# A change to a kernel

A Trainium2 kernel in Tile. Each change is traced through the code before it is run; then its result is given, and at the end why.

## The inputs

From the reference program:

~~~python
D_MODEL = 1024
BATCH = 1
SEQ = 1024
DEPTH = 1
PLE_DIM = 256
MIX_WIDTH = D_MODEL
ATTN_WIDTH = MIX_WIDTH // 2
SGU_WIDTH = MIX_WIDTH - ATTN_WIDTH
HEAD_DIM = 64
N_ATTN_HEADS = ATTN_WIDTH // HEAD_DIM
N_SGU_GROUPS = 4
SGU_GROUP_DIM = SGU_WIDTH // N_SGU_GROUPS
SGU_CHUNK = 128
DILATION_PAIRS = ((128, 1), (512, 4), (2048, 16))
QBLK = 128
D_FF = ((8 * D_MODEL + 3 * 256 - 1) // (3 * 256)) * 256
PROJ_COLS = 3 * ATTN_WIDTH + 2 * SGU_WIDTH
EPS = 1e-6
NEG = -1e30
kernel_name = "hybrid_dilated_attn_gmlp_block"
_drawn_inputs = setup_inputs
def setup_inputs(seed: int = 0) -> dict:
    key = jax.random.key(seed)
    ks = jax.random.split(key, 20)
    f32 = jnp.float32
    def nrm(k, shape, scale):
        return jax.random.normal(k, shape, f32) * scale
    def gain(k, shape):
        return 1.0 + 0.05 * jax.random.normal(k, shape, f32)
    L = DEPTH
    return {
        "x": jax.random.normal(ks[0], (BATCH, SEQ, D_MODEL), f32),
        "p": jax.random.normal(ks[1], (DEPTH, BATCH, SEQ, PLE_DIM), f32),
        "ln_pre_mix": gain(ks[2], (L, D_MODEL)),
        "w_in": nrm(ks[3], (L, D_MODEL, PROJ_COLS), D_MODEL ** -0.5),
        "sgu_ln_g": gain(ks[4], (L, SGU_GROUP_DIM)),
        "sgu_ln_b": nrm(ks[5], (L, SGU_GROUP_DIM), 0.02),
        "w_spatial": nrm(ks[6], (L, N_SGU_GROUPS, SGU_CHUNK, SGU_CHUNK), SGU_CHUNK ** -0.5),
        "b_spatial": gain(ks[7], (L, N_SGU_GROUPS, SGU_CHUNK)),
        "attn_out_norm": gain(ks[8], (L, ATTN_WIDTH)),
        "sgu_out_norm": gain(ks[9], (L, SGU_WIDTH)),
        "w_out": nrm(ks[10], (L, MIX_WIDTH, D_MODEL), MIX_WIDTH ** -0.5),
        "ln_post_mix": gain(ks[11], (L, D_MODEL)),
        "ln_pre_ffn": gain(ks[12], (L, D_MODEL)),
        "w_gate_up": nrm(ks[13], (L, D_MODEL, 2 * D_FF), D_MODEL ** -0.5),
        "w_down": nrm(ks[14], (L, D_FF, D_MODEL), D_FF ** -0.5),
        "ln_post_ffn": gain(ks[15], (L, D_MODEL)),
        "w_pe_gate": nrm(ks[16], (L, D_MODEL, D_MODEL), D_MODEL ** -0.5),
        "b_pe_gate": nrm(ks[17], (L, D_MODEL), 0.02),
        "w_pe_proj": nrm(ks[18], (L, PLE_DIM, D_MODEL), PLE_DIM ** -0.5),
    }
def setup_inputs(seed=0):
    import zlib
    import numpy as np
    out = dict(_drawn_inputs(seed))
    spreads = {}
    factors = {'sgu_ln_g': 15.116, 'sgu_ln_b': 30.38, 'b_pe_gate': 29.152, 'b_spatial': 4.555}
    for name, (base, spread) in spreads.items():
        noise = np.random.default_rng([zlib.crc32(name.encode()), seed]).standard_normal(out[name].shape)
        drawn = base * np.exp(spread * noise) if base else spread * noise
        out[name] = __import__('jax').numpy.asarray(drawn.astype(out[name].dtype))
    for name, factor in factors.items():
        out[name] = (out[name] * factor).astype(out[name].dtype)
    return out
~~~

## The kernel

This version passes the check below. Lines that stand in the diff are not repeated here, as marked.

~~~python
# ... lines 1 to 3 stand in the diff
import concourse.tile as tile
from concourse import mybir
from concourse._compat import with_exitstack
F32 = mybir.dt.float32
F32R = mybir.dt.float32r
AF = mybir.ActivationFunctionType
ALU = mybir.AluOpType
PSUM = bass.MemoryType.PSUM
P = 128
S = 1024
D = 1024
NT = S // P
KT = D // P
H = 8
HD = 64
AW = 512
FF = 2816
PLE = 256
# ... lines 22 to 36 stand in the diff
        uid[0] += 1
        return f"{s}_{uid[0]}"
    def B(dt=F32, shape=(P, 2048)):
        return blk.tile(list(shape), dt, tag="b", name=nm("b"))
    def M(dt=F32, shape=(P, 1024)):
# ... lines 42 to 54 stand in the diff
        nc.vector.tensor_tensor(out=lo, in0=x, in1=f32(hi), op=ALU.subtract)
    def rows(w, k0, nk, c0, ncol):
        return w[k0 * P : (k0 + nk) * P, c0 : c0 + ncol].rearrange("(k p) n -> p k n", p=P)
    w_in, w_out, w_gu, w_dn = (a[n][0] for n in ("w_in", "w_out", "w_gate_up", "w_down"))
    w_pg, w_pp = a["w_pe_gate"][0], a["w_pe_proj"][0]
    def piece_a(w, c0, kk):
        return (4, [(rows(w, 4 * kk, 4, c0, 512), slice(0, 512))])
    def piece_2(w, c0, c1):
# ... lines 63 to 74 stand in the diff
        if g > 0:
# ... lines 76 to 105 stand in the diff
        nc.sync.dma_start(tile_ap, src.partition_broadcast(P))
    def rstd_from(ssq, n, count):
        r = T1(n)
        nc.gpsimd.tensor_scalar(
            out=r, in0=ssq, scalar1=1.0 / count, scalar2=EPS, op0=ALU.mult, op1=ALU.add
        )
        r2 = T1(n)
        nc.gpsimd.tensor_tensor(out=r2, in0=r, in1=mhalf[:, :n], op=ALU.pow)
        return r2
    def sumsq(x, junk):
        acc = T1()
        nc.scalar.activation(junk, x, AF.Square, accum_out=acc)
        return acc
    def norm_apply(dst, x, rstd, g):
        nc.vector.scalar_tensor_tensor(
            out=dst, in0=x, scalar=rstd, in1=g, op0=ALU.mult, op1=ALU.mult
        )
    def transpose_split(src, dst):
        for kk in range(src.shape[1] // 512):
            ps = PB((P, 4, P))
# ... lines 126 to 131 stand in the diff
    def mm3(ps, l, r, first, last):
# ... lines 133 to 214 stand in the diff
                op0=ALU.subtract, op1=ALU.mult,
# ... lines 216 to 494 stand in the diff
    dist = row + (S - P) - col
    count = sum(
# ... lines 497 to 506 stand in the diff
        'w_down', 'ln_post_ffn', 'w_pe_gate', 'b_pe_gate', 'w_pe_proj']
def kernel(**inputs):
    import concourse.bacc as bacc
    from concourse.bass_utils import run_bass_kernel_spmd
    nc = bacc.Bacc("TRN2", target_bir_lowering=False, num_devices=1, dynamic_dma_scratch_size=1024)
    arrays, aps = {}, {}
    given = {n: np.ascontiguousarray(inputs[n]) for n in _INS}
    given.update(shape_constants())
    for name, v in given.items():
        arrays[f"in_{name}"] = v
        aps[name] = nc.dram_tensor(f"in_{name}", v.shape, mybir.dt.from_np(v.dtype), kind="ExternalInput").ap()
    out = nc.dram_tensor("out_0", (1, S, D), F32, kind="ExternalOutput").ap()
    with tile.TileContext(nc) as tc:
        hybrid_block(tc, aps, out)
    r = run_bass_kernel_spmd(nc, [arrays], core_ids=[0])
    return r.results[0]["out_0"]
~~~

## The check

Each version is built for the chip and then run in the instruction-level simulator with its race detector on. The run must end, and the outputs must be finite and agree with the reference within bounds. A version can fail by a data race, a semaphore race, a deadlock, NaN or inf, wrong values, a read of memory that it has not written, or a refusal by the build. The simulator fills memory that was never written with NaN and refuses most reads of bytes that still belong to an earlier tile. Tile gives a tile its slot at its first write; tiles of one tag take their slots in the order in which the code first writes them, while other ready work may be reordered; a deadlock over slots is found when the kernel is built. The race detector takes semaphore waits and drains, with what follows from them, as order. Queue order serves between TensorE's matmuls and transposes, except in the row-tile case below; on another engine it does not order a compute instruction's write after an earlier compute instruction's read, whatever the distance. It also counts as data races, when nothing orders them, two engines on one PSUM bank and 32-partition quadrant, reads included; two matmuls from different row tiles of one tiling mode into one bank and quadrant; and two Pool instructions in which different Q7 cores both read or both write the same 16 partitions, the cores being counted from each operand's start partition. A wait on an engine's compute instruction covers its earlier compute instructions. Most reads of SBUF or PSUM bytes last written under another tensor's name are refused, padding included.

## Change 1, to the kernel above

~~~diff
--- before.py
+++ after.py
@@ -1,3 +1,4 @@
+import heapq
 from contextlib import ExitStack
 import numpy as np
 import concourse.bass as bass
@@ -22,15 +23,35 @@
 EPS = 1e-6
 NEG = -1e30
 DILATIONS = ((128, 1), (512, 4), (2048, 16))
+class Weave:
+    def __init__(self):
+        self.now, self.seq, self.heap = 0.0, 0, []
+    def add(self, us):
+        self.now += us
+    def go(self, gen, after=0.0):
+        self.seq += 1
+        heapq.heappush(self.heap, (self.now + after, self.seq, gen))
+    def pump(self):
+        while self.heap and self.heap[0][0] <= self.now:
+            _, _, gen = heapq.heappop(self.heap)
+            wait = next(gen, None)
+            if wait is not None:
+                self.go(gen, wait)
+    def tick(self, us):
+        self.now += us
+        self.pump()
+    def need(self, ready):
+        while not ready():
+            self.now = max(self.now, self.heap[0][0])
+            self.pump()
 @with_exitstack
 def hybrid_block(ctx: ExitStack, tc, a, out):
     nc = tc.nc
-    blk = ctx.enter_context(tc.tile_pool(name="blk", bufs=21))
-    mid = ctx.enter_context(tc.tile_pool(name="mid", bufs=6))
-    sml = ctx.enter_context(tc.tile_pool(name="sml", bufs=4))
-    gpool = ctx.enter_context(tc.tile_pool(name="gpool", bufs=3))
+    blk = ctx.enter_context(tc.tile_pool(name="blk", bufs=18))
+    mid = ctx.enter_context(tc.tile_pool(name="mid", bufs=13))
+    sml = ctx.enter_context(tc.tile_pool(name="sml", bufs=9))
     cst = ctx.enter_context(tc.tile_pool(name="cst", bufs=1))
-    tiny = ctx.enter_context(tc.tile_pool(name="tiny", bufs=8))
+    tiny = ctx.enter_context(tc.tile_pool(name="tiny", bufs=24))
     psp = ctx.enter_context(tc.tile_pool(name="psp", bufs=8, space=PSUM))
     uid = [0]
     def nm(s):
@@ -42,13 +63,11 @@
         return mid.tile(list(shape), dt, tag="m", name=nm("m"))
     def SM(dt=F32, shape=(P, 512)):
         return sml.tile(list(shape), dt, tag="s", name=nm("s"))
-    def G(src):
-        g = gpool.tile([P, 1024], F32, tag="g", name=nm("g"))
-        return g
     def PB(shape=(P, 512)):
         return psp.tile(list(shape), F32, tag="p", name=nm("p"))
     def T1(n=1):
         return tiny.tile([P, 8], F32, tag="t", name=nm("t"))[:, :n]
+    W = Weave()
     def f32(ap):
         return ap.bitcast(F32)
     def split_lo(lo, x, hi):
@@ -63,12 +82,12 @@
         return (8, [(rows(w, 0, 8, c0, P), slice(0, P)), (rows(w, 0, 8, c1, P), slice(P, 2 * P))])
     def piece_r(w, k0):
         return (2, [(rows(w, k0, 2, 0, 1024), slice(0, 1024))])
+    NG = FF // P // 2
     pieces = []
-    for c0 in (2048, 1536, 1024):
+    for c0 in (1024, 2048, 1536):
         pieces += [piece_a(w_in, c0, kk) for kk in range(2)]
     pieces += [piece_2(w_in, p * P, AW + p * P) for p in range(4)]
-    pieces += [piece_a(w_out, nh * 512, kk) for nh in range(2) for kk in range(2)]
-    NG = FF // P // 2
+    pieces += [piece_a(w_out, nh * 512, kk) for kk in (1, 0) for nh in range(2)]
     for g in range(NG + 1):
         if g < NG:
             pieces += [piece_2(w_gu, n * P, FF + n * P) for n in (2 * g, 2 * g + 1)]
@@ -76,30 +95,41 @@
             pieces.append(piece_r(w_dn, 2 * (g - 1)))
     pieces.append(piece_r(w_pp, 0))
     pieces += [piece_a(w_pg, nh * 512, kk) for nh in range(2) for kk in range(2)]
-    ready = []
-    nextp = [0]
-    def load_piece():
-        k, parts = pieces[nextp[0]]
-        nextp[0] += 1
-        w = 2048 // k
-        raw, hi, lo = B(), B(F32R), B(F32R)
-        rv = raw.rearrange("p (k n) -> p k n", k=k)
-        for src, cols in parts:
-            nc.sync.dma_start(rv[:, :, cols], src)
-        for c in range(2):
-            cs = slice(1024 * c, 1024 * (c + 1))
-            nc.scalar.copy(hi[:, cs], raw[:, cs])
-            split_lo(lo[:, cs], raw[:, cs], hi[:, cs])
-        ready.append(tuple(t.rearrange("p (k n) -> p k n", k=k) for t in (hi, lo)))
-    def ahead(n):
-        while nextp[0] < len(pieces) and len(ready) < n:
-            load_piece()
-    def take(n=1, look=2):
-        ahead(n + look)
-        got = [ready.pop(0) for _ in range(n)]
-        return got if n > 1 else got[0]
+    class Stream:
+        def __init__(self):
+            self.loaded, self.taken, self.ready = 0, 0, {}
+        def load(self, delay=8.0):
+            i = self.loaded
+            self.loaded += 1
+            k, parts = pieces[i]
+            raw = B()
+            rv = raw.rearrange("p (k n) -> p k n", k=k)
+            for src, cols in parts:
+                nc.sync.dma_start(rv[:, :, cols], src)
+            W.go(self.split(i, raw, k), delay)
+        def split(self, i, raw, k):
+            hi, lo = B(F32R), B(F32R)
+            for c in range(4):
+                cs = slice(512 * c, 512 * (c + 1))
+                nc.scalar.copy(hi[:, cs], raw[:, cs])
+                split_lo(lo[:, cs], raw[:, cs], hi[:, cs])
+                if c < 3:
+                    yield 1.0
+            self.ready[i] = tuple(t.rearrange("p (k n) -> p k n", k=k) for t in (hi, lo))
+        def ahead(self, n, delay=8.0):
+            while self.loaded < min(len(pieces), self.taken + n):
+                self.load(delay)
+        def take(self, n=1, look=1):
+            self.ahead(n + look)
+            got = []
+            for _ in range(n):
+                W.need(lambda: self.taken in self.ready)
+                got.append(self.ready.pop(self.taken))
+                self.taken += 1
+            return got if n > 1 else got[0]
+    stream = Stream()
     ident = cst.tile([P, P], F32, name="ident")
-    stat = cst.tile([P, 64], F32, name="stat")
+    fold = cst.tile([P, HD], F32, name="fold")
     mhalf = cst.tile([P, 8], F32, name="mhalf")
     nc.vector.memset(mhalf, -0.5)
     def bcast(tile_ap, src):
@@ -126,6 +156,7 @@
             for j in range(4):
                 c = (4 * kk + j) * P
                 nc.tensor.transpose(ps[:, j, :], src[:, c : c + P], ident)
+            W.add(0.43)
             hi, lo = dst(kk)
             nc.scalar.copy(hi, ps)
             split_lo(lo, ps, hi)
@@ -133,82 +164,114 @@
         nc.tensor.matmul(ps, l[0], r[0], start=first, stop=False)
         nc.tensor.matmul(ps, l[0], r[1], start=False, stop=False)
         nc.tensor.matmul(ps, l[1], r[0], start=False, stop=last)
+    def gemm(ps, terms):
+        for i, (l, r) in enumerate(terms):
+            mm3(ps, l, r, i == 0, i == len(terms) - 1)
+            W.add(0.648)
+            if i % 4 == 3 and i < len(terms) - 1:
+                W.pump()
     class Feat:
         def __init__(self):
-            self.t = {}
+            self.t, self.done = {}, set()
         def tiles(self, half, kk):
             if (half, kk) not in self.t:
                 self.t[half, kk] = tuple(B(F32R, (P, 4, 512)) for _ in range(2))
             return self.t[half, kk]
-        def dst(self, t):
+        def fill(self, t, src):
             c = (t % 4) * P
-            return lambda kk: tuple(x[:, :, c : c + P] for x in self.tiles(t // 4, kk))
+            transpose_split(src, lambda kk: tuple(x[:, :, c : c + P] for x in self.tiles(t // 4, kk)))
+            self.done.add(t)
+        def need(self, *ts):
+            W.need(lambda: all(t in self.done for t in ts))
         def tok(self, t, k):
             c = (t % 4) * P
             return tuple(x[:, k % 4, c : c + P] for x in self.tiles(t // 4, k // 4))
         def wide(self, half, k):
             return tuple(x[:, k % 4, :] for x in self.tiles(half, k // 4))
+    def tok_terms(feat, t, wp):
+        return [
+            (feat.tok(t, k), (wp[k // 4][0][:, k % 4, :], wp[k // 4][1][:, k % 4, :]))
+            for k in range(KT)
+        ]
+    def feat_terms(feat, half, wp, c):
+        return [((wp[0][:, k, c], wp[1][:, k, c]), feat.wide(half, k)) for k in range(KT)]
     x = a["x"][0]
-    g_pre = G(None)
-    nc.sync.dma_start(ident, a["c_ident"])
-    bcast(g_pre, a["ln_pre_mix"][0])
     aT = Feat()
-    def x_tile(t):
-        xt = M()
-        nc.sync.dma_start(xt, x[t * P : (t + 1) * P, :])
+    g_pre = M()
+    xts = {}
+    def x_load(t):
+        xts[t] = M()
+        nc.sync.dma_start(xts[t], x[t * P : (t + 1) * P, :])
+    def x_chain(t):
+        xt = xts.pop(t)
         xn = M()
         rstd = rstd_from(sumsq(xt, xn), 1, D)
         norm_apply(xn, xt, rstd, g_pre)
-        transpose_split(xn, aT.dst(t))
+        yield 3.0
+        aT.fill(t, xn)
+    x_load(0)
+    nc.sync.dma_start(ident, a["c_ident"])
+    bcast(g_pre, a["ln_pre_mix"][0])
+    stream.load(3.0)
+    x_load(1)
+    stream.load(6.0)
+    for t in range(2, 5):
+        x_load(t)
+    for t in range(NT):
+        if t < 5:
+            W.go(x_chain(t), 0.0 if t < 2 else 4.0 * (t - 1))
     lng = cst.tile([P, P], F32, name="lng")
     lnb = cst.tile([P, P], F32, name="lnb")
     bsp = cst.tile([P, 4], F32, name="bsp")
     wsp = cst.tile([P, 4, P], F32, name="wsp")
     wmT = cst.tile([P, 4, P], F32, name="wmT")
+    brow = cst.tile([4, P], F32, name="brow")
+    nc.sync.dma_start(fold, a["c_fold"])
+    bcast(lng, a["sgu_ln_g"][0])
+    bcast(lnb, a["sgu_ln_b"][0])
+    nc.sync.dma_start(brow, a["b_spatial"][0])
+    nc.sync.dma_start(wsp, a["w_spatial"][0].rearrange("g i j -> i g j"))
     def spatial_weights():
-        bcast(lng, a["sgu_ln_g"][0])
-        bcast(lnb, a["sgu_ln_b"][0])
-        nc.sync.dma_start(bsp, a["b_spatial"][0].rearrange("g i -> i g"))
-        nc.sync.dma_start(wsp, a["w_spatial"][0].rearrange("g i j -> i g j"))
         for g in range(4):
             nc.gpsimd.affine_select(
                 out=wsp[:, g, :], in_=wsp[:, g, :], compare_op=ALU.is_ge, fill=0.0,
                 base=0, pattern=[[-1, P]], channel_multiplier=1,
             )
+        yield 4.0
         ps = PB((P, 4, P))
         for g in range(4):
             nc.tensor.transpose(ps[:, g, :], wsp[:, g, :], ident)
         nc.vector.tensor_copy(wmT, ps)
-    def gemm_tok(ps, feat, t, wp, n0=0, n1=512):
-        for k in range(KT):
-            hi, lo = wp[k // 4]
-            mm3(ps, feat.tok(t, k), (hi[:, k % 4, n0:n1], lo[:, k % 4, n0:n1]), k == 0, k == KT - 1)
-    zn = [None, None]
-    us = [None, None]
-    x_tile(0)
-    ahead(1)
-    x_tile(1)
-    ahead(2)
-    wz = take(2, 0)
-    spatial_weights()
+        pb = PB()[:, :4]
+        nc.tensor.transpose(pb, brow, ident[:4, :4])
+        nc.vector.tensor_copy(bsp, pb)
+        W.add(0.5)
+    W.go(spatial_weights(), 20.0)
+    vd = tc.dram_tile([S, AW], F32, name="vd")
+    sgud = tc.dram_tile([S, AW], F32, name="sgud")
+    wv = stream.take(2, 1)
     for t in range(NT):
-        if t + 2 < NT:
-            x_tile(t + 2)
-        if t == 4:
-            ahead(1)
-        if t % 4 == 0:
-            zn[t // 4] = B(F32, (P, 4, 4, P))
-        z = zn[t // 4][:, t % 4]
+        aT.need(t)
+        if t + 5 < NT:
+            x_load(t + 5)
+            W.go(x_chain(t + 5), 8.0)
         ps = PB()
-        gemm_tok(ps, aT, t, wz)
-        nc.scalar.activation(z.rearrange("p g c -> p (g c)"), ps, AF.Gelu_apprx_tanh)
-        st = SM(F32, (P, 4, 8))
-        for g in range(4):
-            nc.vector.bn_stats(st[:, g, :6], z[:, g, :])
+        gemm(ps, tok_terms(aT, t, wv))
+        v = SM()
+        nc.scalar.copy(v, ps)
+        nc.sync.dma_start(vd[t * P : (t + 1) * P, :], v)
+        if t >= 3:
+            stream.ahead(2 + (t - 3) // 2)
+        W.pump()
+    def z_chain(t, z):
+        st = T1(8), T1(8), T1(8), T1(8)
         mv = T1(8).rearrange("p (g c) -> p g c", c=2)
         for g in range(4):
-            nc.vector.bn_aggr(mv[:, g, :], st[:, g, :6])
+            nc.vector.bn_stats(st[g][:, :6], z[:, g, :])
+        for g in range(4):
+            nc.vector.bn_aggr(mv[:, g, :], st[g][:, :6])
         rs = rstd_from(mv[:, :, 1], 4, 1.0)
+        yield 2.0
         for g in range(4):
             nc.vector.tensor_scalar(
                 out=z[:, g, :], in0=z[:, g, :], scalar1=mv[:, g, 0:1], scalar2=rs[:, g : g + 1],
@@ -216,279 +279,374 @@
             )
         nc.vector.tensor_tensor(out=z, in0=z, in1=lng.unsqueeze(1).to_broadcast([P, 4, P]), op=ALU.mult)
         nc.vector.tensor_tensor(out=z, in0=z, in1=lnb.unsqueeze(1).to_broadcast([P, 4, P]), op=ALU.add)
-    wu = take(2, 1)
+    def mix_chain(t, z, u):
+        ps = PB((P, 4, P))
+        for g in range(4):
+            nc.tensor.matmul(ps[:, g, :], wmT[:, g, :], z[:, g, :], start=True, stop=True)
+        W.add(0.9)
+        for g in range(4):
+            ug = u[:, g * P : (g + 1) * P]
+            nc.vector.scalar_tensor_tensor(
+                out=ug, in0=ps[:, g, :], scalar=bsp[:, g : g + 1], in1=ug, op0=ALU.add, op1=ALU.mult
+            )
+        nc.sync.dma_start(sgud[t * P : (t + 1) * P, :], u)
+        return
+        yield
+    wz = stream.take(2, 2)
+    wu = stream.take(2, 1)
     for t in range(NT):
-        if t % 4 == 0:
-            us[t // 4] = B(F32, (P, 4, 512))
+        z = SM(F32, (P, 4, P))
         ps = PB()
-        gemm_tok(ps, aT, t, wu)
-        nc.scalar.activation(us[t // 4][:, t % 4, :], ps, AF.Gelu_apprx_tanh)
-    wv = take(2, 1)
-    vs = [None, None]
-    for t in range(NT):
-        if t % 4 == 0:
-            vs[t // 4] = B(F32, (P, 4, 512))
+        gemm(ps, tok_terms(aT, t, wz))
+        nc.scalar.activation(z.rearrange("p g c -> p (g c)"), ps, AF.Gelu_apprx_tanh)
+        W.go(z_chain(t, z), 0.5)
         ps = PB()
-        gemm_tok(ps, aT, t, wv)
-        nc.scalar.copy(vs[t // 4][:, t % 4, :], ps)
-    for half in range(2):
-        for g in range(4):
-            ps = PB((P, 4, P))
-            nc.tensor.matmul(ps, wmT[:, g, :], zn[half][:, :, g, :], start=True, stop=True)
-            ug = us[half][:, :, g * P : (g + 1) * P]
-            nc.vector.scalar_tensor_tensor(
-                out=ug, in0=ps, scalar=bsp[:, g : g + 1], in1=ug, op0=ALU.add, op1=ALU.mult
+        u = SM()
+        gemm(ps, tok_terms(aT, t, wu))
+        nc.scalar.activation(u, ps, AF.Gelu_apprx_tanh)
+        W.go(mix_chain(t, z, u), 3.0)
+        W.pump()
+    qk = {}
+    def project_qk(pr):
+        wp = stream.take(1, 1 if pr < 3 else 2)
+        hi, lo = B(F32R, (P, 2, 1024)), B(F32R, (P, 2, 1024))
+        for half in range(2):
+            cs = slice(half * 512, (half + 1) * 512)
+            for n in range(2):
+                ps = PB()
+                gemm(ps, feat_terms(aT, half, wp, slice(n * P, (n + 1) * P)))
+                sc = HD**-0.5 if n == 0 else 1.0
+                nc.scalar.mul(hi[:, n, cs], ps, sc)
+                nc.vector.scalar_tensor_tensor(
+                    out=lo[:, n, cs], in0=ps, scalar=sc, in1=f32(hi[:, n, cs]),
+                    op0=ALU.mult, op1=ALU.subtract,
+                )
+                W.pump()
+        qk[pr] = (hi, lo)
+    att = [B(F32, (P, 4, AW)) for _ in range(2)]
+    den = cst.tile([P, H, NT], F32, name="den")
+    rden = cst.tile([P, H, NT], F32, name="rden")
+    nc.vector.memset(den, 0.0)
+    units_left = {t: 4 for t in range(4)}
+    after_block = {}
+    pairs_out = {}
+    def unit(pr, hh, Pq, vhl, bias):
+        h = 2 * pr + hh
+        qh, ql = qk[pr]
+        r = slice(hh * HD, (hh + 1) * HD)
+        es = []
+        for i in (2 * Pq, 2 * Pq + 1):
+            n = P * (i + 1)
+            e = M()
+            qs = slice(i * P, (i + 1) * P)
+            prev = None
+            for c0 in range(0, n, 512):
+                c1 = min(n, c0 + 512)
+                ps = PB()[:, : c1 - c0]
+                nc.tensor.matmul(ps, qh[r, 0, qs], qh[r, 1, c0:c1], start=True, stop=False)
+                nc.tensor.matmul(ps, qh[r, 0, qs], ql[r, 1, c0:c1], start=False, stop=False)
+                nc.tensor.matmul(ps, ql[r, 0, qs], qh[r, 1, c0:c1], start=False, stop=True)
+                W.add(3 * max(0.1, 0.216 * (c1 - c0) / 512))
+                m = T1()
+                o = (7 - i) * P
+                nc.vector.tensor_tensor_reduce(
+                    out=e[:, c0:c1], in0=ps, in1=bias[:, o + c0 : o + c1], scale=-1.0,
+                    scalar=3.0e38 if prev is None else prev, op0=ALU.add, op1=ALU.min, accum_out=m,
+                )
+                prev = m
+            nc.scalar.activation(
+                e[:, :n], e[:, :n], AF.Exp, bias=prev, scale=-1.0, accum_out=den[:, h, i : i + 1]
             )
-    qk = []
-    for pr in range(4):
-        hi, lo = take(1, 2 if pr < 2 else 1)
-        t = B(F32, (P, 2, 1024))
-        qk.append(t)
-        for n in range(2):
-            for half in range(2):
-                ps = PB()
-                for k in range(KT):
-                    c = slice(n * P, (n + 1) * P)
-                    mm3(ps, (hi[:, k, c], lo[:, k, c]), aT.wide(half, k), k == 0, k == KT - 1)
-                nc.scalar.mul(t[:, n, half * 512 : (half + 1) * 512], ps, HD**-0.5 if n == 0 else 1.0)
-    dist, logc = G(None), G(None)
-    nc.sync.dma_start(dist, a["c_dist"])
-    nc.sync.dma_start(logc, a["c_logc"])
-    den = cst.tile([P, NT, H, 2], F32, name="den")
-    nc.vector.memset(den, 0.0)
-    att = [B(F32, (P, 4, 512)) for _ in range(2)]
-    for pr in range(4):
-        qh, ql = B(F32R, (P, 2, 1024)), B(F32R, (P, 2, 1024))
-        for n in range(2):
-            nc.scalar.copy(qh[:, n], qk[pr][:, n])
-            split_lo(ql[:, n], qk[pr][:, n], qh[:, n])
-        vhl, bias = [], []
-        for hh in range(2):
-            h = 2 * pr + hh
-            v = M(F32R, (P, 8, P))
-            for half in range(2):
-                src = vs[half][:, :, h * HD : (h + 1) * HD]
-                hi = v[:, 4 * half : 4 * half + 4, 0:HD]
-                nc.scalar.copy(hi, src)
-                split_lo(v[:, 4 * half : 4 * half + 4, HD:], src, hi)
-            vhl.append(v)
-            b = M()
-            nc.vector.scalar_tensor_tensor(
-                out=b, in0=dist, scalar=-(2.0 ** -(h + 1)), in1=logc, op0=ALU.mult, op1=ALU.add
+            es.append(e)
+            yield 0.3
+        yield 3.0
+        nj = 2 * Pq + 2
+        po = PB()[:, :256]
+        todo = []
+        def av():
+            b, eh, el = todo.pop(0)
+            for jj in range(2):
+                j = 2 * b + jj
+                lone = j == nj - 1
+                for s, ee in ((0, eh), (1, el)):
+                    nc.tensor.matmul(
+                        po[:, P:] if lone else po, vhl[:, j, :],
+                        ee[:, jj, :P] if lone else ee[:, jj, :],
+                        start=(j == 0 and s == 0), stop=(lone and s == 1),
+                    )
+                    W.add(0.107)
+        for b in range(nj // 2):
+            ps = PB((P, 2, 256))
+            for jj in range(2):
+                j = 2 * b + jj
+                lone = j == nj - 1
+                for ii in range(1 if lone else 0, 2):
+                    c = (ii if not lone else 0) * P
+                    nc.tensor.transpose(ps[:, jj, c : c + P], es[ii][:, j * P : (j + 1) * P], ident)
+            W.add(0.4)
+            w = 512 if b < nj // 2 - 1 else 384
+            fl = lambda z: z.rearrange("p a b -> p (a b)")[:, :w]
+            eh, el = SM(F32R, (P, 2, 256)), SM(F32R, (P, 2, 256))
+            nc.scalar.copy(fl(eh), fl(ps))
+            split_lo(fl(el), fl(ps), fl(eh))
+            todo.append((b, eh, el))
+            yield 0.8
+            if len(todo) > 1:
+                av()
+        yield 1.0
+        av()
+        oT = M()[:, :256]
+        nc.scalar.copy(oT, po)
+        yield 1.0
+        if (pr, Pq) not in pairs_out:
+            pairs_out[pr, Pq] = PB((P, 2, 2, HD))
+        pt = pairs_out[pr, Pq]
+        for ii in range(2):
+            nc.tensor.matmul(pt[:, ii, hh, :], oT[:, ii * P : (ii + 1) * P], fold, start=True, stop=True)
+        W.add(0.3)
+        t0 = 2 * Pq
+        nc.vector.reciprocal(rden[:, h, t0 : t0 + 2], den[:, h, t0 : t0 + 2])
+        dst = att[t0 // 4][:, t0 % 4 : t0 % 4 + 2, h * HD : (h + 1) * HD]
+        nc.vector.tensor_tensor(
+            out=dst, in0=pt[:, :, hh, :],
+            in1=rden[:, h, t0 : t0 + 2].unsqueeze(2).to_broadcast([P, 2, HD]), op=ALU.mult,
+        )
+        done_units.add((pr, hh, Pq))
+        if h == H - 1:
+            after_block[Pq]()
+    done_units = set()
+    def attention(ratio):
+        for pr in range(4):
+            while pr not in qk:
+                yield 1.0
+            v = M(F32, (P, 8, P))
+            nc.sync.dma_start(
+                v, vd[:, pr * P : (pr + 1) * P].rearrange("(j p) c -> p j c", p=P)
             )
-            bias.append(b)
-        for Pq in range(4):
-            oT = SM(F32, (P, 2, 256))
+            biases, vhls = [], []
             for hh in range(2):
-                h = 2 * pr + hh
-                r = slice(hh * HD, (hh + 1) * HD)
-                es = []
-                for i in (2 * Pq, 2 * Pq + 1):
-                    n = P * (i + 1)
-                    e = M()
-                    qs = slice(i * P, (i + 1) * P)
-                    prev = None
-                    for c0 in range(0, n, 512):
-                        c1 = min(n, c0 + 512)
-                        ps = PB()[:, : c1 - c0]
-                        nc.tensor.matmul(ps, qh[r, 0, qs], qh[r, 1, c0:c1], start=True, stop=False)
-                        nc.tensor.matmul(ps, qh[r, 0, qs], ql[r, 1, c0:c1], start=False, stop=False)
-                        nc.tensor.matmul(ps, ql[r, 0, qs], qh[r, 1, c0:c1], start=False, stop=True)
-                        m = T1()
-                        o = (7 - i) * P
-                        nc.vector.tensor_tensor_reduce(
-                            out=e[:, c0:c1], in0=ps, in1=bias[hh][:, o + c0 : o + c1], scale=-1.0,
-                            scalar=3.0e38 if prev is None else prev, op0=ALU.add, op1=ALU.min, accum_out=m,
-                        )
-                        prev = m
-                    nc.scalar.activation(
-                        e[:, :n], e[:, :n], AF.Exp, bias=prev, scale=-1.0, accum_out=den[:, i, h, 0:1]
-                    )
-                    es.append(e)
-                nj = 2 * Pq + 2
-                eh, el = B(F32R, (P, 8, 256)), B(F32R, (P, 8, 256))
-                for b in range(nj // 2):
-                    ps = PB((P, 2, 256))
-                    for jj in range(2):
-                        j = 2 * b + jj
-                        lone = j == nj - 1
-                        for ii in range(1 if lone else 0, 2):
-                            c = (ii if not lone else 0) * P
-                            nc.tensor.transpose(ps[:, jj, c : c + P], es[ii][:, j * P : (j + 1) * P], ident)
-                    w = 512 if b < nj // 2 - 1 else 384
-                    fl = lambda z: z.rearrange("p a b -> p (a b)")[:, :w]
-                    dh, dl = eh[:, 2 * b : 2 * b + 2, :], el[:, 2 * b : 2 * b + 2, :]
-                    nc.scalar.copy(fl(dh), fl(ps))
-                    split_lo(fl(dl), fl(ps), fl(dh))
-                po = PB()[:, :256]
-                for j in range(nj):
-                    lone = j == nj - 1
-                    for s, ee in ((0, eh), (1, el)):
-                        nc.tensor.matmul(
-                            po[:, P:] if lone else po, vhl[hh][:, j, :],
-                            ee[:, j, :P] if lone else ee[:, j, :],
-                            start=(j == 0 and s == 0), stop=(lone and s == 1),
-                        )
-                nc.scalar.copy(oT[:, hh, :], po)
-            pt = PB((P, 2, 2, P))
+                b = M()
+                nc.sync.dma_start(b, a["c_bias"][2 * pr + hh])
+                biases.append(b)
+            yield 5.0
             for hh in range(2):
-                for ii in range(2):
-                    nc.tensor.transpose(pt[:, hh, ii, :], oT[:, hh, ii * P : (ii + 1) * P], ident)
-            tmp = SM(F32, (P, 512))[:, :256].rearrange("p (h i c) -> p h i c", h=2, i=2)
-            nc.scalar.copy(tmp, pt[:, :, :, HD:])
-            t0 = 2 * Pq
-            dst = att[t0 // 4][:, t0 % 4 : t0 % 4 + 2, 2 * pr * HD : (2 * pr + 2) * HD]
-            dst = dst.rearrange("p i (h c) -> p h i c", h=2)
-            nc.vector.tensor_tensor(out=dst, in0=pt[:, :, :, :HD], in1=tmp, op=ALU.add)
-    g_out, g_post, g_ffn = G(None), G(None), G(None)
+                vhl = M(F32R, (P, 8, P))
+                src = v[:, :, hh * HD : (hh + 1) * HD]
+                nc.scalar.copy(vhl[:, :, 0:HD], src)
+                split_lo(vhl[:, :, HD:], src, vhl[:, :, 0:HD])
+                vhls.append(vhl)
+            for Pq in range(4):
+                for hh in range(2):
+                    W.go(unit(pr, hh, Pq, vhls[hh], biases[hh]))
+                    yield ratio * (0.9 + 1.35 * Pq)
+    project_qk(0)
+    W.go(attention(1.8))
+    for pr in range(1, 4):
+        project_qk(pr)
+    g_out, g_post, g_ffn = M(), M(), M()
     bcast(g_out[:, :AW], a["attn_out_norm"][0])
     bcast(g_out[:, AW:], a["sgu_out_norm"][0])
+    h1d = tc.dram_tile([S, D], F32, name="h1d")
+    fT = Feat()
+    gs, ga = {}, {}
+    def group_chain(t, v, c, dst):
+        xn = SM()
+        rstd = rstd_from(sumsq(v, xn), 1, AW)
+        norm_apply(xn, v, rstd, g_out[:, c])
+        yield 3.0
+        hl = M(F32R, (P, 2, 4, P))
+        transpose_split(xn, lambda kk: (hl[:, 0], hl[:, 1]))
+        dst[t] = hl
+    def sgu_chain(t):
+        u = SM()
+        nc.sync.dma_start(u, sgud[t * P : (t + 1) * P, :])
+        yield 4.0
+        yield from group_chain(t, u, slice(AW, D), gs)
+    def half_terms(hl, wp):
+        return [((hl[:, 0, k], hl[:, 1, k]), (wp[0][:, k, :], wp[1][:, k, :])) for k in range(4)]
+    def attn_done(Pq):
+        def run():
+            for t in (2 * Pq, 2 * Pq + 1):
+                W.go(group_chain(t, att[t // 4][:, t % 4, :], slice(0, AW), ga), 0.5 + (t % 2))
+        return run
+    for Pq in range(4):
+        after_block[Pq] = attn_done(Pq)
+    W.go(sgu_chain(0))
+    W.go(sgu_chain(1))
+    part = [B(F32, (P, 2, D)) for _ in range(4)]
+    ws = stream.take(2, 1)
+    for t in range(NT):
+        W.need(lambda: t in gs)
+        if t + 2 < NT:
+            W.go(sgu_chain(t + 2))
+        hl = gs.pop(t)
+        for nh in range(2):
+            ps = PB()
+            gemm(ps, half_terms(hl, ws[nh]))
+            nc.scalar.copy(part[t // 2][:, t % 2, nh * 512 : (nh + 1) * 512], ps)
+            W.pump()
     bcast(g_post, a["ln_post_mix"][0])
     bcast(g_ffn, a["ln_pre_ffn"][0])
-    rden = cst.tile([P, NT, H], F32, name="rden")
-    h1d = tc.dram_tile([S, D], F32, name="h1d")
-    fT = Feat()
-    wo = take(4, 0)
-    gt = {}
-    def groups(t):
-        nc.vector.reciprocal(rden[:, t], den[:, t, :, 0])
-        av = att[t // 4][:, t % 4, :].rearrange("p (h c) -> p h c", h=H)
-        nc.vector.tensor_tensor(
-            out=av, in0=av, in1=rden[:, t].unsqueeze(2).to_broadcast([P, H, HD]), op=ALU.mult
-        )
-        src = M()
-        for i, v in enumerate((att[t // 4][:, t % 4, :], us[t // 4][:, t % 4, :])):
-            c = slice(i * AW, (i + 1) * AW)
-            rstd = rstd_from(sumsq(v, src[:, c]), 1, AW)
-            norm_apply(src[:, c], v, rstd, g_out[:, c])
-        gh, gl = M(F32R, (P, 8, P)), M(F32R, (P, 8, P))
-        transpose_split(src, lambda kk: (gh[:, 4 * kk : 4 * kk + 4], gl[:, 4 * kk : 4 * kk + 4]))
-        gt[t] = (gh, gl)
-    def project(t):
-        gh, gl = gt.pop(t)
+    def h_chain(t, xt):
+        m = part[t // 2][:, t % 2, :]
+        f = M()
+        rstd = rstd_from(sumsq(m, f), 1, D)
+        norm_apply(m, m, rstd, g_post)
+        nc.vector.tensor_tensor(out=m, in0=m, in1=xt, op=ALU.add)
+        nc.sync.dma_start(h1d[t * P : (t + 1) * P, :], m)
+        yield 3.0
+        rstd = rstd_from(sumsq(m, f), 1, D)
+        norm_apply(f, m, rstd, g_ffn)
+        yield 3.5
+        fT.fill(t, f)
+    wa = stream.take(2, 1)
+    for t in range(NT):
+        W.need(lambda: t in ga)
+        hl = ga.pop(t)
         xt = M()
         nc.sync.dma_start(xt, x[t * P : (t + 1) * P, :])
-        pss = []
-        h1 = M()
-        acc = T1(2)
         for nh in range(2):
             ps = PB()
-            for k in range(KT):
-                hi, lo = wo[2 * nh + k // 4]
-                mm3(ps, (gh[:, k], gl[:, k]), (hi[:, k % 4], lo[:, k % 4]), k == 0, k == KT - 1)
-            nc.scalar.activation(
-                h1[:, nh * 512 : (nh + 1) * 512], ps, AF.Square, accum_out=acc[:, nh : nh + 1]
-            )
-            pss.append(ps)
-        ssq = T1()
-        nc.gpsimd.tensor_tensor(out=ssq, in0=acc[:, 0:1], in1=acc[:, 1:2], op=ALU.add)
-        rstd = rstd_from(ssq, 1, D)
-        for nh in range(2):
-            c = slice(nh * 512, (nh + 1) * 512)
-            norm_apply(h1[:, c], pss[nh], rstd, g_post[:, c])
-        nc.vector.tensor_tensor(out=h1, in0=h1, in1=xt, op=ALU.add)
-        nc.sync.dma_start(h1d[t * P : (t + 1) * P, :], h1)
-        f = xt
-        rstd = rstd_from(sumsq(h1, f), 1, D)
-        norm_apply(f, h1, rstd, g_ffn)
-        transpose_split(f, fT.dst(t))
-    groups(0)
-    for t in range(NT):
-        if t + 1 < NT:
-            groups(t + 1)
-        project(t)
-    acc_t = [B(F32, (P, 2, 1024)) for _ in range(4)]
+            gemm(ps, half_terms(hl, wa[nh]))
+            dst = part[t // 2][:, t % 2, nh * 512 : (nh + 1) * 512]
+            nc.vector.tensor_tensor(out=dst, in0=ps, in1=dst, op=ALU.add)
+            W.pump()
+        W.go(h_chain(t, xt), 0.5)
+    acc_t = [None] * NT
     ys = {}
-    def gate_up(g):
-        yh, yl = B(F32R, (P, 2, 1024)), B(F32R, (P, 2, 1024))
-        ys[g] = (yh, yl)
-        for n in range(2):
-            hi, lo = take(1, 2)
-            for half in range(2):
-                pg, pu = PB(), PB()
-                for m, ps in ((0, pg), (1, pu)):
-                    c = slice(m * P, (m + 1) * P)
-                    for k in range(KT):
-                        mm3(ps, (hi[:, k, c], lo[:, k, c]), fT.wide(half, k), k == 0, k == KT - 1)
-                cs = slice(half * 512, (half + 1) * 512)
+    def gate_up_unit(g, n, half, wp):
+        yh, yl = ys[g]
+        pg, pu = PB(), PB()
+        for m, ps in ((0, pg), (1, pu)):
+            gemm(ps, feat_terms(fT, half, wp, slice(m * P, (m + 1) * P)))
+            if m == 0:
                 sg = SM()
                 nc.scalar.activation(sg, pg, AF.Silu)
-                y = SM()
-                nc.vector.tensor_tensor(out=y, in0=pu, in1=sg, op=ALU.mult)
-                nc.scalar.copy(yh[:, n, cs], y)
-                split_lo(yl[:, n, cs], y, yh[:, n, cs])
-    def down(g, after=None):
+            W.pump()
+        cs = slice(half * 512, (half + 1) * 512)
+        y = SM()
+        nc.vector.tensor_tensor(out=y, in0=pu, in1=sg, op=ALU.mult)
+        nc.scalar.copy(yh[:, n, cs], y)
+        split_lo(yl[:, n, cs], y, yh[:, n, cs])
+    def gate_up(g):
+        ys[g] = B(F32R, (P, 2, 1024)), B(F32R, (P, 2, 1024))
+        if g == 0:
+            wp = stream.take(2, 1)
+            for half in range(2):
+                fT.need(*range(4 * half, 4 * half + 4))
+                for n in range(2):
+                    gate_up_unit(g, n, half, wp[n])
+        else:
+            for n in range(2):
+                wp = stream.take(1, 2)
+                for half in range(2):
+                    gate_up_unit(g, n, half, wp)
+    def down(g):
         yh, yl = ys.pop(g)
-        hi, lo = take(1, 2 if g < NG - 1 else 0)
+        hi, lo = stream.take(1, 2)
         for t in range(NT):
             ts = slice(t * P, (t + 1) * P)
+            if g == 0:
+                acc_t[t] = M()
             for nh in range(2):
                 cs = slice(nh * 512, (nh + 1) * 512)
                 ps = PB()
-                for k in range(2):
-                    mm3(ps, (yh[:, k, ts], yl[:, k, ts]), (hi[:, k, cs], lo[:, k, cs]), k == 0, k == 1)
-                dst = acc_t[t // 2][:, t % 2, cs]
+                gemm(ps, [((yh[:, k, ts], yl[:, k, ts]), (hi[:, k, cs], lo[:, k, cs])) for k in range(2)])
+                dst = acc_t[t][:, cs]
                 if g == 0:
                     nc.vector.tensor_copy(dst, ps)
                 else:
                     nc.vector.tensor_tensor(out=dst, in0=ps, in1=dst, op=ALU.add)
+                W.pump()
+            if g == NG - 1:
+                W.go(ffn_out(t), 0.5)
+    p = a["p"][0][0]
+    h2s = {}
+    gains = []
+    def ffn_out(t):
+        y = acc_t[t]
+        g_pf = gains[0]
+        h1 = M()
+        nc.sync.dma_start(h1, h1d[t * P : (t + 1) * P, :])
+        junk = M()
+        rstd = rstd_from(sumsq(y, junk), 1, D)
+        norm_apply(y, y, rstd, g_pf)
+        nc.vector.tensor_tensor(out=y, in0=y, in1=h1, op=ALU.add)
+        while t > 1 and t - 2 not in h2s:
+            yield 1.0
+        yield 5.0
+        hT = B(F32R, (P, 2, 8, P))
+        transpose_split(y, lambda kk: (hT[:, 0, 4 * kk : 4 * kk + 4], hT[:, 1, 4 * kk : 4 * kk + 4]))
+        h2s[t] = (y, hT)
+    def embed_prep():
+        for src in ("ln_post_ffn", "b_pe_gate"):
+            g = M()
+            bcast(g, a[src][0])
+            gains.append(g)
+    pT = []
+    def p_chain():
+        pT.extend(B(F32R, (P, 2, 1024)) for _ in range(2))
+        for t in range(0, NT, 2):
+            pt = SM()
+            nc.sync.dma_start(
+                pt.rearrange("p (t c) -> p t c", t=2),
+                p[t * P : (t + 2) * P, :].rearrange("(t p) c -> p t c", p=P),
+            )
+            yield 5.0
+            ps = PB((P, 4, P))
+            for tt in range(2):
+                for k in range(2):
+                    c = tt * PLE + k * P
+                    nc.tensor.transpose(ps[:, 2 * k + tt, :], pt[:, c : c + P], ident)
+            W.add(0.43)
+            hi, lo = (x[:, :, t * P : (t + 2) * P].rearrange("p k (t c) -> p k t c", t=2) for x in pT)
+            pv = ps.rearrange("p (k t) c -> p k t c", k=2)
+            nc.scalar.copy(hi, pv)
+            split_lo(lo, pv, hi)
     for g in range(NG + 1):
         if g < NG:
             gate_up(g)
+        if g == NG - 1:
+            embed_prep()
+        if g == NG:
+            W.go(p_chain())
         if g > 0:
             down(g - 1)
-    g_pf, b_pe = G(None), G(None)
-    bcast(g_pf, a["ln_post_ffn"][0])
-    bcast(b_pe, a["b_pe_gate"][0])
-    p = a["p"][0][0]
-    pT = tuple(B(F32R, (P, 2, 1024)) for _ in range(2))
-    for t in range(0, NT, 2):
-        ps = PB((P, 4, P))
-        for tt in range(2):
-            pt = SM()[:, :PLE]
-            nc.sync.dma_start(pt, p[(t + tt) * P : (t + tt + 1) * P, :])
-            for k in range(2):
-                nc.tensor.transpose(ps[:, 2 * k + tt, :], pt[:, k * P : (k + 1) * P], ident)
-        hi, lo = (x[:, :, t * P : (t + 2) * P].rearrange("p k (t c) -> p k t c", t=2) for x in pT)
-        pv = ps.rearrange("p (k t) c -> p k t c", k=2)
-        nc.scalar.copy(hi, pv)
-        split_lo(lo, pv, hi)
-    wpp = take(1, 0)
-    wpg = take(4, 0)
-    h2s = {}
-    def finish_ffn(t):
-        y = acc_t[t // 2][:, t % 2, :]
-        h1 = M()
-        nc.sync.dma_start(h1, h1d[t * P : (t + 1) * P, :])
-        h2 = M()
-        rstd = rstd_from(sumsq(y, h2), 1, D)
-        norm_apply(h2, y, rstd, g_pf)
-        nc.vector.tensor_tensor(out=h2, in0=h2, in1=h1, op=ALU.add)
-        hT = B(F32R, (P, 2, 8, P))
-        transpose_split(h2, lambda kk: (hT[:, 0, 4 * kk : 4 * kk + 4], hT[:, 1, 4 * kk : 4 * kk + 4]))
-        h2s[t] = (h2, hT)
-    def embed(t):
-        h2, hT = h2s.pop(t)
+    wpp = stream.take(1, 1)
+    pps = {}
+    for t in range(NT):
         ts = slice(t * P, (t + 1) * P)
+        if t % 2 == 0:
+            pps[t // 2] = B(F32, (P, 2, D))
         for nh in range(2):
             cs = slice(nh * 512, (nh + 1) * 512)
-            pg, pp = PB(), PB()
-            for k in range(KT):
-                hi, lo = wpg[2 * nh + k // 4]
-                mm3(pg, (hT[:, 0, k], hT[:, 1, k]), (hi[:, k % 4], lo[:, k % 4]), k == 0, k == KT - 1)
-            for k in range(2):
-                mm3(pp, (pT[0][:, k, ts], pT[1][:, k, ts]), (wpp[0][:, k, cs], wpp[1][:, k, cs]), k == 0, k == 1)
+            ps = PB()
+            gemm(ps, [((pT[0][:, k, ts], pT[1][:, k, ts]), (wpp[0][:, k, cs], wpp[1][:, k, cs])) for k in range(2)])
+            nc.scalar.copy(pps[t // 2][:, t % 2, cs], ps)
+            W.pump()
+        stream.ahead(min(4, 1 + t // 2))
+    wpg = stream.take(4, 0)
+    b_pe = gains[1]
+    for t in range(NT):
+        W.need(lambda: t in h2s)
+        h2, hT = h2s[t]
+        ts = slice(t * P, (t + 1) * P)
+        pp = pps[t // 2][:, t % 2, :]
+        for nh in range(2):
+            cs = slice(nh * 512, (nh + 1) * 512)
+            ps = PB()
+            gemm(ps, [
+                ((hT[:, 0, k], hT[:, 1, k]),
+                 (wpg[2 * nh + k // 4][0][:, k % 4, :], wpg[2 * nh + k // 4][1][:, k % 4, :]))
+                for k in range(KT)
+            ])
             gate = SM()
-            nc.vector.tensor_tensor(out=gate, in0=pg, in1=b_pe[:, cs], op=ALU.add)
+            nc.vector.tensor_tensor(out=gate, in0=ps, in1=b_pe[:, cs], op=ALU.add)
             nc.scalar.activation(gate, gate, AF.Sigmoid)
-            nc.vector.tensor_tensor(out=gate, in0=pp, in1=gate, op=ALU.mult)
-            nc.vector.tensor_tensor(out=h2[:, cs], in0=h2[:, cs], in1=gate, op=ALU.add)
-        nc.sync.dma_start(out[0][ts, :], h2)
-    finish_ffn(0)
-    for t in range(NT):
-        if t + 1 < NT:
-            finish_ffn(t + 1)
-        embed(t)
+            nc.vector.tensor_tensor(out=gate, in0=pp[:, cs], in1=gate, op=ALU.mult)
+            nc.vector.tensor_tensor(out=gate, in0=gate, in1=h2[:, cs], op=ALU.add)
+            nc.sync.dma_start(out[0][ts, cs], gate)
+            W.pump()
 def shape_constants():
     row = np.arange(P)[:, None]
     col = np.arange(S)[None, :]
@@ -497,10 +655,11 @@
         ((dist >= 0) & (dist % d == 0) & (dist <= w)).astype(np.int64) for w, d in DILATIONS
     )
     logc = np.where(count > 0, np.log(np.maximum(count, 1)), NEG)
+    slopes = 2.0 ** -(np.arange(H) + 1.0)
     return {
         "c_ident": np.eye(P, dtype=np.float32),
-        "c_dist": dist.astype(np.float32),
-        "c_logc": logc.astype(np.float32),
+        "c_fold": np.tile(np.eye(HD), (2, 1)).astype(np.float32),
+        "c_bias": (logc - slopes[:, None, None] * dist).astype(np.float32),
     }
 _INS = ['x', 'p', 'ln_pre_mix', 'w_in', 'sgu_ln_g', 'sgu_ln_b', 'w_spatial', 'b_spatial',
         'attn_out_norm', 'sgu_out_norm', 'w_out', 'ln_post_mix', 'ln_pre_ffn', 'w_gate_up',
~~~

### Trace

1. Hunks in order.
- `Weave` orders generators at trace time. It touches no memory itself.
- Pools: `blk` 21→18 (8 KiB, tag b), `mid` 6→13 (4 KiB, m), `sml` 4→9 (2 KiB, s), `tiny` 8→24, `gpool` dropped, PSUM still 8.
- `pieces` is reordered. `Stream` replaces `load_piece`/`take`: raw, hi and lo remain tag b, and the splits are delayed. `fold` replaces `stat`.
- `gemm` and `Feat.done` are added. x loading becomes chains in tag m. `brow` is transposed into `bsp`.
- v goes to DRAM `vd` and mixed u to DRAM `sgud`. The z and u tiles move to tag s.
- q/k are split straight from PSUM. Attention becomes `unit` generators with `pairs_out` PSUM tiles and `fold` matmuls. `den` and `rden` are reshaped.
- w_out is done in two halves through four `part` tiles (b). `acc_t` becomes eight m tiles.
- The end: `ffn_out` makes `hT` (b), `p_chain` makes `pT` (b), `pps` holds four b tiles, and then `wpg`. The constants become `c_fold` and `c_bias`.

2. Space in bytes. blk 147456, mid 53248, sml 18432, tiny 24×32 = 768. cst: ident 512, fold 256, mhalf 32, lng 512, lnb 512, bsp 32 padded, wsp 2048, wmT 2048, brow 512, den 256, rden 256 = 6976. The sum is 226880. The Trainium skill's SBUF page gives 224 KiB of active memory, 229376 bytes. Less the 1024 of `dynamic_dma_scratch_size` that is about 228,200, which leaves about 1,300. It fits on the printed figures.

3. Is the new `bsp` path legal? `brow` is [4,128] in SBUF, `ident[:4, :4]` starts at partition 0, and the output is 128×4 in PSUM, copied by VectorE. The DMA writes `brow` before the transpose. The fold product is `oT.T @ fold`, 128×64 into PSUM with K = 128. The halves of `po` (v_hi and v_lo rows) are added by the stacked identities, which replaces transpose plus add. Both forms are legal.

4. Does `pairs_out` break accumulation? hh = 0 and hh = 1 write disjoint columns of one bank, each with `start=True, stop=True`. The second start clears only bits, and no group stays open. VectorE's read of hh = 0 and TensorE's later write share a bank, and Tile orders such a pair. Values survive.

5. `den[:, h, i]` is written by the Exp accumulator before `reciprocal(rden...)`, and `memset(den, 0.0)` comes first. `after_block` is filled right after `project_qk(3)` with no pump in between, so `after_block[Pq]()` at h = 7 finds its entry. `vd` rows are written by all eight t before attention reads them under the same DRAM tile.

6. Slots of tag b, v phase. aT 8, wv 4, piece 2 holds 2. At t = 5 piece 3 holds raw, hi, lo = 3, and raw 4 makes 18. It fits. Later, `wu = stream.take(2, 1)` starts splits 5 and 6 at the same weave time: aT 8, wz 4, piece 4 2, piece 5 3, piece 6 3 = 20. Is that a deadlock? The remaining chunks of split 5 need no new b tile and release raw 5. Of the b tiles the z gemms read only aT and wz, and finishing them releases wz. Raw 5 and wz do not depend on the blocked `lo`, so this excess only delays.

7. Projection of pair 3: aT 8, its weights 2, att 2 and qk[3] 2 = 14 are pinned. Pairs 0 to 2 drain through attention, which asks for no b tile besides att. This closes.

8. FFN steady state, first write of `ys[g+1]`: fT 8, ys[g] 2, gate pieces 4, the down piece 2, ys[g+1] 2 = 18. The raw of the down piece is released by its own split. It is exactly full and moves: the first gate piece is freed after its two halves, and that makes room for the next raw.

9. The end. Which b tiles must be live before the first embed iteration can release anything? Each t reads `hT[t]`, `pps[t // 2]` and all of `wpg`: nh = 0 uses wpg[0], wpg[1], and nh = 1 uses wpg[2], wpg[3]. `hT[0]` is released only after the nh = 1 gemm of t = 0, `pps[0]` only after t = 1, and wpg only after t = 7. So wpg's 8 hi/lo tiles must coexist with every hT and pps first written earlier in code order.

10. How many hT come earlier? `ffn_out(t)` starts 0.5 after step t of `down(10)`, yields 5.0 and writes `hT = B(F32R, (P, 2, 8, P))`, 2×8×128×4 = 8192 bytes, one b slot. Does `while t > 1 and t - 2 not in h2s` throttle this? `h2s[t]` is set when chain t itself finishes its transposes, not when embed consumes it, and embed reads `h2s[t]` without popping. It bounds only spacing. A step of `down` is 4×0.648 = 2.6, so hT[0] lands near 8 and hT[1] near 11. With E the end of `down`, hT[5] lands by about E+4 and hT[7] by about E+10.

11. When do the wpg splits come? After `wpp = stream.take(1, 1)` only wpg[0] is loaded ahead. The `pps` loop lasts 8×2.6 = 20.7. `stream.ahead(min(4, 1 + t // 2))` loads wpg[1] at t = 2 (near E+8), wpg[2] at t = 4 (near E+13) and wpg[3] at t = 6 (near E+18). Each split is 8 later: wpg[2] near E+21, wpg[3] near E+26. By then all eight hT and all four pps (pps[3] first written at t = 6) precede them in tag order, and the margins are far wider than the transposes' 0.43 additions.

12. Count at split of wpg[2]: hT 8, pps 4, wpg[0] and wpg[1] 4 = 16. pT and wpp can drain. raw wpg[2] makes 17 and its hi 18. Its `lo` needs a 19th. raw wpg[2] is released only after that `lo` reads it; any slot taken by raw wpg[3] only tightens this. hT and pps wait for embed, which waits for wpg[2] and wpg[3]. Nothing outside can free a slot: the only ready work, the nh = 0 gemm of t = 0, releases no b tile. Unlike step 6, every holder depends on the blocked tile. Even without the raws, 8+4+8 = 20 exceeds 18. The cycle is real.

13. Tag m there: acc_t 8, gains 2, h1 and junk 2 = 12 of 13, so it adds no separate blockage.

14. Weighing. No race, illegal operand or unwritten read was found on the printed lines, and space fits by about 1,300 bytes. The b slot cycle at the end holds on every schedule, because first writes of a tag keep code order. The forecast is that the build finds a deadlock over slots of `blk`, with the `wpg` split waiting behind eight `hT` and four `pps`.

Verdict before the run: it deadlocks (chance of passing: 7 in 100).

### Result

The version deadlocked.

~~~text
DeadlockException: Deadlock detected!
Tile b_1663_9591 (needed by I-9593, InstTensorCopy from kernel.py::114) is waiting for a slot of tag 'b' of pool 'blk' (bufs=18); all of that tag's slots are held by b_1567_9142, b_1568_9143, b_1575_9165, b_1579_9192, b_1597_9264, b_1603_9296, b_1619_9357, b_1624_9387, b_1627_9402, b_1636_9438, b_1640_9461, b_1642_9470, b_1649_9511, b_1652_9528, b_1655_9546, b_1657_9555, b_1658_9556, b_1660_9569.
If the tiles on a line above must be live at the same time, raise bufs= for their tag or give some of them another tag.
  line 678, in kernel: with tile.TileContext(nc) as tc:
~~~

## Trying a fix

Steps 9 to 12 found it. b_1663 is the `hi` of the third `wpg` piece. The 18 holders are eight `hT`, four `pps`, two split `wpg` pairs and two raws. The chains must wait for a finished output tile, which leaves two `hT` alive.

~~~diff
--- before.py
+++ after.py
@@ -564,4 +564,5 @@
     h2s = {}
     gains = []
+    embedded = set()
     def ffn_out(t):
         y = acc_t[t]
@@ -573,5 +574,5 @@
         norm_apply(y, y, rstd, g_pf)
         nc.vector.tensor_tensor(out=y, in0=y, in1=h1, op=ALU.add)
-        while t > 1 and t - 2 not in h2s:
+        while t > 1 and t - 2 not in embedded:
             yield 1.0
         yield 5.0
@@ -648,4 +649,5 @@
             nc.sync.dma_start(out[0][ts, cs], gate)
             W.pump()
+        embedded.add(t)
 def shape_constants():
     row = np.arange(P)[:, None]
~~~

Before the output loop only `hT[0]` and `hT[1]` exist. With four `pps`, eight `wpg` halves and one last raw that is 15 of 18; `pT` and `wpp` drain by themselves. Polling chains stay in the heap, and `h2s[t]` needs only step t - 2, so `W.need` ends. No tile or byte is added. The risk is a race or wrong value elsewhere in the rewrite, which the deadlock hid. Chance of passing: 80 in 100.

The patched version passed the check.

The run confirms that bounding live `hT` removes the slot deadlock and that nothing behind it fails the check; the patched version was not run on a chip. The patch cures the fault and leaves the rest of the change in place. In code order it gives up the overlap of the transposes for `hT[2]` to `hT[7]` with `down(10)` and the `pps` loop. Two is not the limit: a throttle that allows three `hT`, 3+4+8+1 = 16, also fits by count.

## Why change 1 failed

Tile gives slots of one tag at first write, in code order; that is Tile's stated rule. A tile first written ahead of its consumer therefore holds a slot that the consumer's own later tiles cannot pass. Before the change, `finish_ffn(t + 1)` was called one tile ahead of `embed(t)`, so in code order two `hT` overlapped at most. The projection of `p` stayed in PSUM as `pp`, so no `pps` tile existed, and all of `wpg` was taken before the first `hT`.

On a chip. The build stops while the instructions are being ordered, so no program exists and nothing reaches a chip.

The trace in hindsight. Steps 9 to 11 decided it, with step 12's total of 20 against 18: the throttle follows the filling of `h2s`, and all of `wpg` must coexist with eight `hT` and four `pps`.

Step 12 is false in "raw wpg[2] makes 17 and its hi 18. Its `lo` needs a 19th". By step 11's own times, raw `wpg[3]` is loaded near E+18, before the split near E+21. So 16 + 2 raws = 18 and the `hi` is the 19th, as the first try has it. The cause is unchanged.

The patched version keeps the loops of steps 6 to 8, so their closures stand under the same 18 slots.

To carry over. When trace-time generators fill a shared tag ahead of their consumer, check whether the throttle counts what the consumer has finished or only what has been filled; one of the second kind does not bound the tiles that are live. Then add up every tile, raw staging included, that must be live before the consumer's first release.
